# A change to a kernel

A Trainium2 kernel in raw Bass. Each change is traced through the code before it is run; then its result is given, and at the end why.

## The inputs

From the reference program:

~~~python
D_MODEL = 1024
BATCH = 1
SEQ = 512
DEPTH = 1
CHUNK = 64
N_META = 16
PAD = CHUNK - N_META
A_KDIM = 128
A_HEADS = D_MODEL // A_KDIM
A_FDIM = A_HEADS * A_KDIM
A_WIDTH = D_MODEL // 2
A_VDIM = A_WIDTH // A_HEADS
POOL_WINDOWS = (2, 4, 8, 16)
B_GROUPS = 4
B_WIDTH = D_MODEL // 2
B_GDIM = B_WIDTH // B_GROUPS
N_BRANCH = 2
SPLITS = (A_FDIM, 2 * A_FDIM, 2 * A_FDIM + A_WIDTH, 2 * A_FDIM + 2 * A_WIDTH,
          2 * A_FDIM + 2 * A_WIDTH + B_WIDTH, 2 * A_FDIM + 2 * A_WIDTH + B_WIDTH + D_MODEL)
IN_COLS = 2 * A_FDIM + 2 * A_WIDTH + B_WIDTH + N_BRANCH * D_MODEL
D_FF = ((8 * D_MODEL // 3 + 127) // 128) * 128
CONV_W = 3
EPS = 1e-6
DEPTH_2 = 2
HEAD_DIM = 64
N_Q_HEADS = 12
N_KV_HEADS_A = 4
N_MEM_HEADS = 4
N_MEM = 256
MIX_WIDTH = (N_Q_HEADS + N_MEM_HEADS) * HEAD_DIM
W_IN_A = (N_Q_HEADS + 2 * N_KV_HEADS_A + N_MEM_HEADS) * HEAD_DIM
W_IN_B = (3 * N_Q_HEADS + N_MEM_HEADS) * HEAD_DIM
WINDOW = 128
BLOCK = 128
GRID_W = 64
NA_ROWS_MAX = 8
NA_COLS = 16
def setup_inputs(seed=0):
    out = dict(first_inputs(seed))
    for name, value in second_inputs(seed + 1).items():
        if name != "x":
            out[name + "_2"] = value
    return out
def setup_inputs(seed=0):
    import zlib
    import numpy as np
    out = dict(_drawn_inputs(seed))
    spreads = {}
    factors = {'b_f': 8.0,
     'head_norm_g': 2.733,
     'conv_b': 8.0,
     'norm_mix_2': 6.479,
     'norm_ffn_2': 2.726,
     'norm_mem_2': 8.0,
     'norm_final_2': 2.875,
     'sink_a_2': 4.831}
    for name, (base, spread) in spreads.items():
        noise = np.random.default_rng([zlib.crc32(name.encode()), seed]).standard_normal(out[name].shape)
        drawn = base * np.exp(spread * noise) if base else spread * noise
        out[name] = __import__('jax').numpy.asarray(drawn.astype(out[name].dtype))
    for name, factor in factors.items():
        out[name] = (out[name] * factor).astype(out[name].dtype)
    return out
~~~

## The kernel

This version passes the check below. Parts that the changes do not touch are left out, as marked.

~~~python
from contextlib import ExitStack
import concourse.bass as bass
from concourse import mybir
from concourse.alu_op_type import AluOpType as ALU
ACT = mybir.ActivationFunctionType
AX = mybir.AxisListType
F32 = mybir.dt.float32
F32R = mybir.dt.float32r
U8 = mybir.dt.uint8
P = 128
D = 1024
KD = D // P
# ... lines 13 to 25 left out
PADC = 16
# ... lines 27 to 32 left out
QH = 12
KVA = 4
MH = 4
AH = QH + MH
NMEM = 256
# ... lines 38 to 44 left out
    at, n = {}, 0
# ... lines 46 to 48 left out
        at[name] = n
# ... lines 50 to 53 left out
    at, n = {}, 0
    for name, width in (("ident", P), ("ones", P), ("eps", 1), ("slopes", QH), ("pair_ones", P), ("restart", T1),
                        ("first_counts", 64)):
        at[name] = n
# ... lines 58 to 60 left out
def build(nc, t):
    pc, cc = columns(), constant_columns()
    ctx = ExitStack()
    with ctx:
# ... lines 65 to 67 left out
        def sb(at, name, shape, dt=F32):
# ... lines 69 to 93 left out
        at = [region]
# ... lines 95 to 98 left out
        pin = sb(at, "pin", [P, 4, PADC + T1])
# ... lines 100 to 102 left out
        at = [first_rows]
# ... lines 104 to 111 left out
        at = [scratch]
# ... lines 113 to 120 left out
        at = [scratch + 5 * 4 * T1]
# ... lines 122 to 124 left out
        at = [region + 2 * HEADS * 4 * T1]
        mix_hi = sb(at, "mix_hi", [P, KD, T1], F32R)
        mix_lo = sb(at, "mix_lo", [P, KD, T1], F32R)
        at = [region]
# ... lines 129 to 139 left out
        at = [k_lo_unused]
# ... lines 141 to 148 left out
        at = [scratch + 5 * 4 * T1]
# ... lines 150 to 159 left out
        at = [region]
# ... lines 161 to 174 left out
        at = [fixed[0] - 2 * 4 * KD * T1]
        ls_third = sb(at, "ls2", [P, 4, 3 * P])
        last_bias = sb(at, "bias2", [P, 3 * NMEM])
        bias = [(first_bias, sb([(spare_bias, early_con)[l]], f"bias1_{l}", [P, 3 * NMEM]), last_bias)
# ... lines 179 to 181 left out
        pin_hi, pin_lo = ([sb([region + slot * 4 * T1], f"pin_{kind}{g}", [P, T1], F32R) for g, slot in enumerate(slots)]
                          for kind, slots in (("hi", (3, 1, 11, 6)), ("lo", (7, 2, 5, 15))))
        at = [scratch]
        lf = sb(at, "lf", [P, T1])
        kk = sb(at, "kk", [P, T1])
        A = sb(at, "A", [P, T1])
# ... lines 188 to 207 left out
        def late(x):
            return x[:, QLO:T1]
# ... lines 210 to 247 left out
        const_loaded, late_loaded = sem("const_loaded"), sem("late")
# ... lines 249 to 261 left out
        pools = stage("pool", "step", "ready", "sum", "free")
        mx = stage("mx", "clear", "ln", "scan", "sub", "exp", "mul_r", "mul_l", "k", "kd_sub", "kd_exp", "log_k", "less", "qe_exp",
                   "qe", "turn", "score_read", "minus_ref", "kdt", "meta", "states", "vh", "o", "o_read")
        oas = stage("oa", "sq", "inv", "scaled", "z", "hi", "lo", "last_lo", "pin_lo", "sum")
# ... lines 266 to 271 left out
            def at(self, name, count):
                return self.sems[name], count + self.base[name]
# ... lines 274 to 284 left out
        late_counts = {"z": 0, "z_hi": KD, "z_lo": KD, "sq": KD, "acc": KD + 1, "sum": 1, "root": 1, "inv": 6, "wide": 1,
                       "copied": 1}
        twice = {**late_counts, "sq": 2 * KD, "acc": 2 * KD + 2, "root": 2, "inv": 15, "wide": 2}
        n2, norm_a0, norm_f0, norm_a1, norm_f1 = rounds("late", late_counts, twice, late_counts,
# ... lines 289 to 291 left out
        ffn_counts = {"conv": 6 * FH, "sig": 2 * FH, "si": 2 * FH, "g": 2 * FH, "hi": 2 * FH, "lo": 2 * FH}
        f1, *ffn2 = rounds("ffn", ffn_counts, {**ffn_counts, "conv": 0}, {**ffn_counts, "conv": 0})
        masks_ready = sem("masks_ready")
        mem_loaded, mem_step, mem_turned = sem("mem_loaded"), sem("mem_step"), sem("mem_turned")
        mem_hi, mem_lo = sem("mem_hi"), sem("mem_lo")
        mem_keys, mem_values = sem("mem_keys"), sem("mem_values")
        att_counts = {"mk_hi": 1, "mk_lo": 1, "scaled": 10, "q_hi": 10, "q_lo": 10, "va": 1, "vd": 1, "v23": 1, "s": 4 * AH, "ls": 4 * AH, "neg": AH, "exp": 4 * AH, "t": 4 * AH,
                      "pa": 3 * AH, "pd": AH, "y": AH, "sum": QH, "inv": AH, "out": AH, "bias": QH,
                      "turned": KD, "hi": KD, "lo": KD}
        ATT_START = {"s": 12, "ls": 12, "t": 12, "pa": 1, "pd": 1, "y": 2, "out": 3, "bias": 3}
        atts = rounds("att", {**att_counts, "bias": 0}, {**att_counts, "sum": 0, "scaled": 14, "q_hi": 14, "q_lo": 14, "va": 2, "vd": 2}, start=ATT_START)
        last = stage("last", "sq", "acc", "z", "turned", "rows", "add", "sum", "root", "inv", "out_dve", "out_pool", "out_act")
        ones_set = sem("ones_set")
        rpb_loaded = [sem(f"rpb_loaded{i}") for i in range(3)]
        att_loaded, out_sent = sem("att_loaded"), sem("out_sent")
        STREAM = [("qf", 16, UNIT), ("v", 4, UNIT), ("pinog", 8, UNIT), ("gates", 16, UNIT), ("branch", 8, UNIT),
                  ("out", 8, UNIT)]
# ... lines 309 to 339 left out
        def z_tile(x, k, tokens):
            return late(x[:, k, :]) if tokens == CONV else x[:, k, 0:tokens]
# ... lines 342 to 361 left out
        def ls(r, b):
# ... lines 363 to 429 left out
        def _(sp):
            sp.dma_start(con[:, 0:P], t["constants"][:, 0:P]).then_inc(ident_loaded, 16)
            sp.dma_start(meta_rows[:, :], t["meta_tokens"]).then_inc(meta_loaded, 16)
            def load(n, s, src, kt=KD, width=P):
                sp.wait_ge(lo_done, n + 1)
                sp.dma_start(raw[s][:, 0:kt * width].rearrange("p (k c) -> p k c", k=kt), src)\
# ... lines 436 to 438 left out
            for c in range(CHUNKS):
                sp.dma_start(x_rows[:, c, :], t["x"][0, c * P:(c + 1) * P, :]).then_inc(x_loaded[c], 16)
                if c == 0:
                    load(n, 0, cols(w_in, 0))
                    sp.dma_start(par[:, :], t["parameters"]).then_inc(par_loaded, 16)
            load(n + 1, 1, cols(w_in, D))
            sp.dma_start(con[:, P:], t["constants"][:, P:]).then_inc(const_loaded, 16)
            with sp.Fori(0, HEADS - 1) as h:
                load(n + 2 * h + 2, 0, cols(w_in, h * P + P))
                load(n + 2 * h + 3, 1, cols(w_in, h * P + (D + P)))
            sp.dma_start(mask_rows[:, :], t["level_masks"]).then_inc(late_loaded, 16)
            sp.dma_start(pool_w[:, :, :], t["w_pool"][0].rearrange("g c d -> c g d")).then_inc(late_loaded, 16)
            for i in range(4):
                load(UNITS["v"] + i, i % 2, cols(w_in, 2 * D, 2, 2 * i, 512), 2, 512)
            for first, c0 in ((0, 2 * D + 2 * WIDTH), (4, 2 * D + WIDTH)):
                with sp.Fori(0, 2) as i:
# ... lines 455 to 457 left out
            with sp.Fori(0, HEADS) as h:
# ... lines 459 to 462 left out
            for name, w in (("branch", w_branch), ("out", t["w_out"][0])):
                with sp.Fori(0, 4) as i:
# ... lines 465 to 467 left out
            def ffn(tag, w_up, w_down):
                for b, half in enumerate("ab"):
                    if tag == "" and b == 1:
                        sp.wait_ge(used, UNITS["up_a"] + 2)
                        sp.dma_start(mem_rows[:, :, :], t["mem_2"][0].rearrange("(c p) d -> p c d", p=P))\
                          .then_inc(mem_loaded, 16)
                        sp.dma_start(att_con[:, :], t["attention_constants"]).then_inc(att_loaded, 16)
                    with sp.Fori(0, FH) as j:
# ... lines 476 to 481 left out
                    with sp.Fori(0, 4) as i:
# ... lines 483 to 485 left out
            def downs_and_memory():
                w_down = t["w_down"][0]
                for u, (kind, m) in enumerate(MERGED):
# ... lines 489 to 493 left out
                    if m % 4 < 2:
                        load(n, s, cols(w, m % 4 * P))
                    else:
                        load(n, s, cols(w, MH * HD, 4, 4 * (m % 2), MH * HD), 4, MH * HD)
            ffn("", t["w_up"][0], t["w_down"][0])
            def bias_load(h, r):
                sp.wait_ge(*atts[1].at("bias", h - 2))
                sp.dma_start(rpb_raw[r][:, :], t["rpb"][bass.ds(h, 1), :, :].rearrange("o q x -> (o q) x"))\
                  .then_inc(rpb_loaded[r], 16)
            for l in range(2):
                w = (t["w_in_a_2"], t["w_in_b_2"])[l][0]
                qkw = (QH + (KVA, QH)[l]) * HD
                vw = (KVA, QH)[l] * HD
                n = UNITS[f"qk{l}"]
                for i in range(qkw // (2 * P)):
                    if l == 1 and 2 <= i < 5:
                        sp.wait_ge(used, n + 2)
# ... lines 511 to 521 left out
                if l == 1:
                    with sp.Fori(0, QH // 3 - 1) as g:
                        for r in range(3):
                            bias_load(3 * g + (3 + r), r)
                with sp.Fori(0, 3) as i:
# ... lines 527 to 529 left out
            for c in range(CHUNKS):
                sp.wait_ge(last[("out_dve", "out_pool")[c % 2]], c // 2 + 1)
                sp.wait_ge(last["out_act"], c + 1)
                sp.dma_start(t["out"][0, c * P:(c + 1) * P, :], out_rows[:, c, :]).then_inc(out_sent, 16)
            sp.wait_ge(out_sent, 16 * CHUNKS)
        @block.gpsimd
        def _(pool):
# ... lines 537 to 540 left out
            for name, count in ATT_START.items():
                pool.nop().then_inc(atts[0][name], count)
# ... lines 543 to 551 left out
            pool.memset(pin[:, :, 0:PADC], 0.0).then_inc(pools["step"], 1)
# ... lines 553 to 556 left out
            for g, w in enumerate(WINDOWS):
                pool.wait_ge(ps_free[g % 2], FREED["pinog"][g % 2] + 2 + g // 2)
                src, lag = pin[:, g, :], 1
                for r in range(g + 1):
                    dst = (pool_a, pool_b)[r % 2]
                    pool.wait_ge(pools["step"], steps)
                    pool.tensor_tensor(dst[:, lag:], src[:, lag:], src[:, 0:PADC + T1 - lag], ALU.add)\
# ... lines 564 to 568 left out
                pool.tensor_tensor(src[:, PADC:PADC + 16], src[:, PADC:PADC + 16], con[:, c0:c0 + 16], ALU.mult)\
                    .then_inc(pools["step"], 1)
                pool.tensor_scalar(src[:, PADC + 16:], src[:, PADC + 16:], 1.0 / w, 1.0, ALU.mult, ALU.mult)\
# ... lines 572 to 574 left out
                pool.tensor_tensor(pin[:, g, PADC:], src[:, PADC:], pin[:, g, PADC:], ALU.subtract)\
                    .then_inc(pools["ready"], 1)
                pool.wait_ge(pools["ready"], g + 1)
            def low(src, hi, lo, done):
                pool.tensor_tensor(lo, src, hi.bitcast(F32), ALU.subtract).then_inc(done, 1)
            for p in range(3):
                pool.wait_ge(oas["hi"], p + 5)
                low(late(qf[:, 4 * p, :]), late(z_hi[:, p, :]), late(z_lo[:, p, :]), oas["lo"])
            with pool.Fori(0, 4) as i:
                for s in range(2):
                    m = 2 * i + s
                    pool.wait_ge(brs["hi"], m + 1)
                    low(late(zt[s]), late(mix_hi[:, m, :]), late(mix_lo[:, m, :]), brs["lo"])
# ... lines 588 to 596 left out
            for x, heads in ((v_tok, QH), (mv, MH)):
# ... lines 598 to 600 left out
            for l in range(2):
                s = atts[l]
                pool.wait_ge(att_loaded, 16)
                pool.wait_ge(*s.at("q_lo", (9, 13)[l]))
                def biases(h, g, r):
                    pool.wait_ge(rpb_loaded[r], 16 * g + 16)
                    pool.wait_ge(*s.at("ls", 4 * h - 8))
                    for v in range(3):
                        mask = att_con[:, 3 * P + 4 * HB * v:3 * P + 4 * HB * (v + 1)]
                        x = pool.tensor_tensor(
                            blocked(bias[l][r][:, v * NMEM:(v + 1) * NMEM]), blocked(rpb_raw[r][:, :]),
                            mask.rearrange("p (n o c) -> p n o c", o=1, c=HB).to_broadcast([P, 4, GRID_R, HB]),
                            ALU.add)
                    x.then_inc(s["bias"], 1)
# ... lines 615 to 623 stand in the diff
            for half in range(2):
                c = 2 * half + 1
                pool.wait_ge(last["inv"], 6 * half + 6)
                done = (DONE, 4 * P)[half]
# ... lines 628 to 630 left out
        def _(act):
            def split_hi(n, s, width=UNIT):
                act.wait_ge(w_loaded[s], (n - s) * 8 + 16)
                act.wait_ge(used, n + 1)
                act.activation(w_hi[s][:, 0:width], raw[s][:, 0:width], ACT.Copy).then_inc(hi_done, 1)
# ... lines 636 to 644 left out
            def x_copy(k):
                act.wait_ge(n1["lo"], k + 2)
                act.activation(H[:, k, META:], z_bank(k), ACT.Copy).then_inc(x_copied["act"], 1)
# ... lines 648 to 650 left out
            act.activation(H[:, :, 0:META], ps[0][:, 1, 0:KD * META].rearrange("p (k t) -> p k t", k=KD), ACT.Copy)\
# ... lines 652 to 656 left out
            act.activation(zx_hi[:, :, 0:META], z_meta[:, :, :], ACT.Copy).then_inc(n1["hi"], 1)
# ... lines 658 to 674 left out
            act.activation(row_scale[:, 0:KEYS + P], ps[3][:, 0, 0:KEYS + P], ACT.Copy).then_inc(n1["factor"], 1)
            act.activation(row_scale[:, KEYS + P:], ps[3][:, 1, 0:P], ACT.Copy).then_inc(n1["factor"], 1)
# ... lines 677 to 685 left out
            def late_scale(s, tokens, into=row_scale):
                act.wait_ge(*s.at("wide", 1))
                act.activation(shaped(tokens, into), psv(tokens, 3), ACT.Copy).then_inc(s["copied"], 1)
            n = UNITS["qf"]
            def qf_step(h):
                split_hi(n + 2 * h + 2, 0)
                act.wait_ge(used, n + 2 * h + 3)
                act.activation(two(late(sig)), out516(0), ACT.Sigmoid).then_inc(qs["sig"], 1)
# ... lines 694 to 697 left out
            def raw_step(h):
# ... lines 699 to 704 left out
                act.activation(late(sig), late(qf[:, 2 * h, :]), ACT.Sigmoid).then_inc(qs["sig"], 1)
# ... lines 706 to 719 left out
            def logarithms(h):
                act.wait_ge(mx["scan"], h + 1)
                act.activation(lf[:, :], qf[:, 2 * h + 1, :], ACT.Ln, scale=lbc[:, 1, h:h + 1],
                               bias=lbc[:, 0, h:h + 1]).then_inc(mx["ln"], 1)
            def keys(h):
                if h:
                    act.wait_ge(mx["turn"], 10 * (h - 1) + 2)
                act.activation(kk[:, 0:KEYS], qf[:, 2 * h + 1, 0:KEYS], ACT.Identity, scale=lbc[:, 2, h:h + 1],
                               bias=lbc[:, 1, h:h + 1])
                act.activation(chunked(kk[:, KEYS:], 2), chunked(qf[:, 2 * h + 1, KEYS:], 2)[:, :, ::-1], ACT.Identity,
                               scale=lbc[:, 2, h:h + 1], bias=lbc[:, 1, h:h + 1]).then_inc(mx["k"], 1)
            def log_keys(h):
# ... lines 732 to 734 left out
                act.activation(chunked(B[:, KEYS:], 2), last_keys(), ACT.Ln, bias=tiny[:, :]).then_inc(mx["log_k"], 1)
# ... lines 736 to 749 left out
            act.activation(V0[:, :], ps[1][0:META, 0, :], ACT.Copy).then_inc(ps_free[1], 1)
            act.activation(V[:, 0:2, :], ps[2][:, :, :], ACT.Copy).then_inc(vs["act"], 1)
            split_hi(n + 5, 1)
            n = UNITS["pinog"]
            with act.Fori(0, 2) as i:
                for s in range(2):
                    split_hi(n + 2 * i + s + 2, s)
                    act.wait_ge(used, n + 2 * i + s + 3)
                    act.activation(two(pin[:, 2 * i + s, PADC:]), out528(s), ACT.Copy).then_inc(ps_free[s], 1)
# ... lines 759 to 762 left out
            def key_decays(h):
                act.wait_ge(mx["less"], h + 1)
                for g in range(2):
                    act.activation(kd[:, g * META:(g + 1) * META], B[:, 0:META], ACT.Exp,
                                   bias=A[:, META - 1 - g:META - g])
                for c in range(3):
                    lo = META + c * P
                    ends = B[:, lo:lo + P]
                    x = act.activation(kd[:, 2 * META + c * P:2 * META + (c + 1) * P], ends if c < 2 else ends[:, ::-1],
                                       ACT.Exp, bias=A[:, lo + P - 1:lo + P])
                x.then_inc(mx["kd_exp"], 1)
            def last_decays(h):
                x, half = x_of(h, 6)[:, :], P // 2
                act.activation(minus_ref[:, :], A[:, META + half - 1:META + 3 * P + half:P], ACT.Copy, scale=-1.0)\
                   .then_inc(mx["minus_ref"], 1)
                act.wait_ge(mx["turn"], 10 * h + turn_of(3) + 2)
                for c in range(CHUNKS):
                    lo, to = META + c * P, c % 2 * P + c // 2 * half
                    first = B[:, lo:lo + half]
                    act.activation(x[:, to:to + half], first if c < 2 else first[:, ::-1], ACT.Exp,
                                   bias=A[:, lo + half - 1:lo + half])
                act.wait_ge(mx["minus_ref"], h + 1)
                for c in range(CHUNKS):
                    lo = META + c * P + half
                    e = act.activation(x[:, 2 * P + c * half:2 * P + (c + 1) * half], A[:, lo:lo + half], ACT.Exp,
                                       bias=minus_ref[:, c:c + 1])
                e.then_inc(mx["exp"], 1)
            def take_last(h):
                act.wait_ge(mx["turn"], 10 * h + turn_of(6) + 2)
                act.wait_ge(mx["score_read"], 9 * h + 10)
                for g in range(2):
                    rows = slice(g * VD, (g + 1) * VD)
                    x = act.activation(sc[rows, :].rearrange("p (g c s j) -> p g c s j", g=2, c=2, s=2)[:, g, :, 1, :],
                                       ps[2][rows, turn_of(6) % 2, 0:SEQ // 2].rearrange("p (c g j) -> p c g j", c=2, g=2)
                                       [:, :, g, :], ACT.Copy)
# ... lines 798 to 805 left out
            for j in range(4):
# ... lines 807 to 813 left out
                act.activation(two(late(og_sigma[s])), out516(s), ACT.Sigmoid).then_inc(og_sig, 1)
# ... lines 815 to 817 left out
            def head(h):
# ... lines 819 to 828 left out
                act.activation(two(late(gates[:, h, :])), out516(0), ACT.Copy).then_inc(ps_free[0], 1)
# ... lines 830 to 832 left out
                act.activation(vh[:, :, :], V[:, :, h * VD:(h + 1) * VD], ACT.Copy).then_inc(mx["vh"], 1)
                act.activation(vh0[:, :], V0[:, h * VD:(h + 1) * VD], ACT.Copy).then_inc(mx["vh"], 1)
                if h in POOL_HEADS:
                    g = POOL_HEADS.index(h)
                    act.wait_ge(pools["sum"], g + 1)
                    act.activation(two(late(pin[:, g, PADC:])), out516(0), ACT.Identity, scale=vec("pool_scale", g))\
# ... lines 839 to 844 stand in the diff
                expo(h, 5)
                last_decays(h)
                if h + 1 < HEADS:
                    keys(h + 1)
# ... lines 849 to 858 stand in the diff
                    split_hi(n + 2 * h + 3, 1)
            def taken(p):
                act.wait_ge(mx["o"], 2 * p + 3)
                act.activation(chunked(qf[:, 4 * p, META:], CHUNKS)[:, ::2, :], chunked(ps[3][:, 0, 0:2 * P], 2),
                               ACT.Copy).then_inc(mx["o_read"], 1)
                for g in range(2):
                    act.activation(chunked(qf[g * VD:(g + 1) * VD, 4 * p, META:], CHUNKS)[:, 1::2, :],
                                   chunked(ps[3][(1 - g) * VD:(2 - g) * VD, 0, 2 * P:], 2),
                                   ACT.Copy).then_inc(mx["o_read"], 1)
                act.activation(qf[:, 4 * p, QLO:META], ps[3][:, 1, 96:96 + META - QLO], ACT.Copy).then_inc(mx["o_read"], 1)
            def squared(p):
                act.wait_ge(mx["o_read"], O_READS * (p + 1) + 1)
                act.activation(late(qf[:, 4 * p + 1, :]), late(qf[:, 4 * p, :]), ACT.Square).then_inc(oas["sq"], 1)
            def inverse(p, i):
                act.wait_ge(oas["sum"], p + 1)
                act.activation(two(late(qf[:, 4 * p + 2, :])), out516(i), ACT.Ln, scale=1.0 / VD, bias=eps)\
                   .then_inc(pools["free"], 1)
                act.wait_ge(pools["free"], (4, 6, 7, 8)[p])
                act.activation(late(qf[:, 4 * p + 2, :]), late(qf[:, 4 * p + 2, :]), ACT.Exp, scale=-0.5).then_inc(oas["inv"], 1)
# ... lines 878 to 882 left out
            for p in range(3):
                act.wait_ge(oas["z"], p + 1)
                act.activation(late(z_hi[:, p, :]), late(qf[:, 4 * p, :]), ACT.Copy).then_inc(oas["hi"], 1)
# ... lines 886 to 890 left out
            act.wait_ge(oas["z"], 4)
            act.activation(late(z_hi[:, 3, :]), late(qf[:, 12, :]), ACT.Copy).then_inc(oas["hi"], 1)
            n = UNITS["branch"]
            for i in range(4):
                for s in range(2):
                    m = 2 * i + s
                    act.activation(late(gates[:, m, :]), late(gates[:, m, :]), ACT.Sigmoid).then_inc(brs["sig"], 1)
                    act.activation(late(gates[:, HEADS + m, :]), late(gates[:, HEADS + m, :]), ACT.Sigmoid)\
# ... lines 899 to 901 left out
                    act.activation(late(mix_hi[:, m, :]), late(zt[s]), ACT.Copy).then_inc(brs["hi"], 1)
            def residual_squares(name, tokens, sems, g=None, g2=None, order=None):
                n, freed = UNITS[name], FREED[name]
                def one(m, s, width):
                    if sems:
                        act.wait_ge(ps_free[s], freed[s] + 2 + m // 2)
                        hi, x, square = z_tile(z_hi, m, tokens), h_tile(tokens, m), sq[s][:, 0:tokens]
                        if order:
# ... lines 910 to 916 left out
                            act.activation(hi, z, ACT.Copy).then_inc(sems["z_hi"], 1)
# ... lines 918 to 981 left out
            def last_squares():
# ... lines 983 to 1004 left out
                for half in range(2):
                    lo = half * HALF_SEQ
                    act.wait_ge(last["add"], half + 1)
# ... lines 1008 to 1021 left out
            def ffn(tag, tokens, s, norm, own, before=None, between=None, **scales):
                for b, half in enumerate("ab"):
# ... lines 1024 to 1027 left out
                    def body(j, width, first=False):
# ... lines 1029 to 1042 left out
                        act.activation(g_hi[:, j, 0:tokens], gv[:, 0:tokens], ACT.Copy).then_inc(s["hi"], 1)
# ... lines 1044 to 1060 left out
            def layer(l):
# ... lines 1062 to 1111 left out
                def exps(h, r, memory, blocks):
                    for b in blocks:
                        lo, width = span(memory, b, l)
                        act.activation(ls(r, b)[:, lo:lo + width], ls(r, b)[:, lo:lo + width], ACT.Exp,
                                       bias=neg_max[r][:, b:b + 1])\
# ... lines 1117 to 1125 left out
                def step(h, r, n_, g):
# ... lines 1127 to 1132 left out
                    if mid:
                        act.wait_ge(*s.at("neg", h))
                        if l == 0 and not memory:
                            act.activation(sink_exp[(h - 1) % 4][:, :], neg_max[(r + 2) % 3][:, :], ACT.Exp,
                                           bias=vec("sink", h - 1))
# ... lines 1138 to 1168 left out
        def _(dve):
# ... lines 1170 to 1183 left out
                dve.tensor_tensor(yy, y, y, ALU.mult).then_inc(n1["inv"], 1)
                dve.wait_ge(n1["inv"], 3)
                dve.tensor_tensor(f, yy, v, ALU.mult).then_inc(n1["inv"], 1)
                dve.wait_ge(n1["inv"], 4)
                dve.tensor_scalar(f, f, -0.5, 1.5, ALU.mult, ALU.add).then_inc(n1["inv"], 1)
                dve.wait_ge(n1["inv"], 5)
                dve.tensor_tensor(better, y, f, ALU.mult).then_inc(n1["inv"], 1)
# ... lines 1191 to 1206 left out
            dve.tensor_tensor_reduce(x_product[:, :], x_rows[:, CHUNKS - 1, :], x_rows[:, CHUNKS - 1, :], 1.0, 0.0,
                                     ALU.mult, ALU.add, stat[:, 6, CHUNKS:CHUNKS + 1]).then_inc(n1["sq_last"], 1)
            dve.wait_ge(n1["sq"], 4)
            dve.wait_ge(n1["sq_last"], 1)
            dve.tensor_scalar(stat[:, 0, 0:5], stat[:, 6, 0:5], 1.0 / D, EPS, ALU.mult, ALU.add).then_inc(n1["inv"], 1)
# ... lines 1212 to 1219 left out
            dve.tensor_tensor(lbc[:, 0, :], lb0, lbc[:, 2, :], ALU.subtract).then_inc(lb_step, 1)
            dve.tensor_tensor(lbc[:, 1, :], lb1, lbc[:, 2, :], ALU.subtract).then_inc(lb_step, 1)
            def norm_inverse(s, tokens):
                n, width = pieces(tokens)
                v, root, y, yy, f, better = (stat[0:width, i, 0:n] for i in range(6))
                dve.wait_ge(*s.at("sum", 1))
                dve.tensor_scalar(v, ps[2][0:width, 0, 0:n], 1.0 / D, EPS, ALU.mult, ALU.add).then_inc(s["inv"], 1)
# ... lines 1227 to 1229 left out
                dve.tensor_tensor(yy, y, y, ALU.mult).then_inc(s["inv"], 1)
                dve.wait_ge(*s.at("inv", 3))
                dve.tensor_tensor(f, yy, v, ALU.mult).then_inc(s["inv"], 1)
                dve.wait_ge(*s.at("inv", 4))
                dve.tensor_scalar(f, f, -0.5, 1.5, ALU.mult, ALU.add).then_inc(s["inv"], 1)
                dve.wait_ge(*s.at("inv", 5))
                dve.tensor_tensor(better, y, f, ALU.mult).then_inc(s["inv"], 1)
                dve.wait_ge(*s.at("wide", 1))
            def late_mean(s, tokens):
                n, width = pieces(tokens)
                dve.wait_ge(*s.at("sum", 1))
                dve.tensor_scalar(stat[0:width, 0, 0:n], ps[2][0:width, 0, 0:n], 1.0 / D, EPS, ALU.mult, ALU.add)\
                   .then_inc(s["inv"], 1)
            def late_inverse(s, tokens, row=0, done=1, roots=1):
# ... lines 1244 to 1248 left out
                dve.tensor_tensor(yy, y, y, ALU.mult).then_inc(s["inv"], 1)
                dve.wait_ge(*s.at("inv", done + 2))
                dve.tensor_tensor(f, yy, v, ALU.mult).then_inc(s["inv"], 1)
                dve.wait_ge(*s.at("inv", done + 3))
                dve.tensor_scalar(f, f, -0.5, 1.5, ALU.mult, ALU.add).then_inc(s["inv"], 1)
                dve.wait_ge(*s.at("inv", done + 4))
                dve.tensor_tensor(better, y, f, ALU.mult).then_inc(s["inv"], 1)
            n = UNITS["qf"]
            dve.wait_ge(n1["factor"], 2)
            for h in range(RAW_HEADS):
# ... lines 1259 to 1268 left out
                dve.tensor_tensor(query, query, late(sig), ALU.mult).then_inc(qs["q"], 1)
# ... lines 1270 to 1278 left out
            with dve.Fori(RAW_HEADS, HEADS) as h:
                split_lo(n + 2 * h + 2, 0)
                dve.wait_ge(qs["sig"], h + 1)
                dve.tensor_tensor(two(late(qf[:, 2 * h, :])), out516(0), two(late(sig)), ALU.mult).then_inc(ps_free[0], 1)
                split_lo(n + 2 * h + 3, 1)
            def scan(h):
                dve.wait_ge(mx["ln"], h + 1)
                dve.tensor_tensor_scan(A[:, :], restart, lf[:, :], 0.0, ALU.mult, ALU.add).then_inc(mx["scan"], 1)
            def less_decay(h):
                dve.wait_ge(mx["scan"], h + 2)
                dve.wait_ge(mx["log_k"], h + 1)
                dve.tensor_tensor(B[:, :], B[:, :], A[:, :], ALU.subtract).then_inc(mx["less"], 1)
# ... lines 1291 to 1294 left out
            dve.tensor_tensor(lbc[:, 0, :], lbc[:, 2, :], lbc[:, 3, :], ALU.add).then_inc(lb_step, 1)
# ... lines 1296 to 1300 left out
            dve.tensor_scalar(lbc[:, 1, :], lbc[:, 0, :], -1.0, 1.0, ALU.mult, ALU.add).then_inc(lb_step, 1)
            dve.tensor_scalar(lbc[:, 2, :], lbc[:, 0, :], 1.0, -1.0, ALU.mult, ALU.add).then_inc(lb_step, 1)
# ... lines 1303 to 1318 left out
            def sub(h, l):
# ... lines 1320 to 1325 left out
                dve.tensor_tensor(queries_of(x[:, :], l), aright, ref, ALU.subtract)
                first_keys, last_keys_ = keys_of(x[:, :], l)
                dve.tensor_tensor(first_keys, first_left(A[:, :], l)[1], first_left(B[:, :], l)[0], ALU.add)
                dve.tensor_tensor(last_keys_, last_left(A[:, :], l)[1], last_left(B[:, :], l)[0], ALU.add)\
                   .then_inc(mx["sub"], 1)
            def gated(j):
                s = j % 2
                dve.wait_ge(og_sig, j + 1)
                dve.tensor_tensor(two(late(og[:, j, :])), out516(s), two(late(og_sigma[s])), ALU.mult)\
# ... lines 1335 to 1354 left out
            def head(h):
# ... lines 1356 to 1369 left out
                       .then_inc(mx["score_read"], 1)
                if h:
                    sub(h, 2)
                mul_right(0)
# ... lines 1374 to 1384 stand in the diff
                    pair = slice(g * 2 * P, (g + 1) * 2 * P)
                    x = dve.tensor_tensor(chunked(sc[:, pair], 2), chunked(ps[2][:, 0, pair], 2),
                                          (ident, ident[:, ::-1])[g].rearrange("p (c t) -> p c t", c=1)
                                          .to_broadcast([P, 2, P]), ALU.mult)
# ... lines 1389 to 1396 left out
                take(h, 2)
                sub(h, 5)
                mul_right(4)
                take(h, 3)
# ... lines 1401 to 1406 stand in the diff
                dve.copy_predicated(sc0[:, 2:4], meta_mask, ps[3][0:META, 1, 3:7][:, ::3][:, ::-1]).then_inc(mx["meta"], 1)
                dve.wait_ge(mx["turn"], 10 * h + 8)
                dve.wait_ge(mx["qe_exp"], 2 * h + 2)
                dve.tensor_copy(st[:, 0, :], ps[2][:, 0, 0:VD]).then_inc(mx["states"], 1)
                for c in range(1, 4):
                    dve.wait_ge(mx["states"], 3 * h + c)
                    x = dve.scalar_tensor_tensor(st[:, c, :], st[:, c - 1, :], dec[:, c - 1:c],
                                                 ps[2][:, 0, c * VD:(c + 1) * VD], ALU.mult, ALU.add)
# ... lines 1415 to 1428 left out
            def scaled_pair(p):
                tile = late(qf[:, 4 * p, :])
                dve.wait_ge(oas["inv"], p + 1)
                dve.scalar_tensor_tensor(tile, tile, vec("head_g", p), late(qf[:, 4 * p + 2, :]),
                                         ALU.mult, ALU.mult).then_inc(oas["scaled"], 1)
                dve.wait_ge(oas["scaled"], p + 1)
                dve.tensor_tensor(tile, tile, late(og[:, p, :]), ALU.mult).then_inc(oas["z"], 1)
# ... lines 1436 to 1440 left out
            dve.wait_ge(oas["hi"], 8)
            dve.tensor_tensor(late(z_lo[:, 3, :]), late(qf[:, 12, :]), late(z_hi[:, 3, :]).bitcast(F32), ALU.subtract)\
               .then_inc(oas["last_lo"], 1)
            n = UNITS["branch"]
            def mixed(m, s, early=False):
                dve.wait_ge(used, n + m + 3)
                dve.wait_ge(brs["sig"], 2 * m + 2)
                dve.tensor_tensor(two(late(ta)), out516(2 * s), two(late(gates[:, m, :])), ALU.mult).then_inc(brs["a"], 1)
                dve.tensor_tensor(two(late(tb)), out516(2 * s + 1), two(late(gates[:, HEADS + m, :])), ALU.mult)\
# ... lines 1450 to 1454 left out
                dve.tensor_tensor(late(zt[s]), late(ta), late(tb), ALU.add).then_inc(brs["mixed"], 1)
# ... lines 1456 to 1462 left out
            def residual(name, tokens, sems, g=None, twice=False, order_in=None, order_out=None):
# ... lines 1464 to 1468 left out
                def add(m, s, i):
# ... lines 1470 to 1475 left out
                    dve.tensor_tensor(tile, tile, more, ALU.add).then_inc(ps_free[s], 1)
# ... lines 1477 to 1515 left out
            def memory_split():
                for k in range(KD):
                    dve.wait_ge(mem_hi, k + 1)
                    dve.scalar_tensor_tensor(mz_lo[:, k, :], turned_memory(k), vec("mem_g", k),
                                             mz_hi[:, k, :].bitcast(F32), ALU.mult, ALU.subtract).then_inc(mem_lo, 1)
            def merged_residual():
# ... lines 1522 to 1526 left out
                    dve.tensor_tensor(stat[:, 11, 0:4], stat[:, 5, 0:4], stat[:, 5, 0:4], ALU.mult).then_inc(s["inv"], 1)
# ... lines 1528 to 1540 left out
                for u, (kind, m) in enumerate(MERGED):
                    i = m % 2
                    if kind == "down":
                        dve.wait_ge(used, n + u + 3)
                        dve.tensor_tensor(h_tile(SEQ, m), h_tile(SEQ, m), psv(SEQ, i), ALU.add).then_inc(ps_free[i], 1)
# ... lines 1546 to 1567 left out
            def last_residual():
                n = UNITS["down1_b"]
                dve.memset(acc[:, 0:SEQ], 0.0).then_inc(last["acc"], 1)
                for m in range(KD - 1):
                    s = m % 2
                    dve.wait_ge(used, n + m + 3)
                    dve.tensor_tensor(H[:, m, META:], H[:, m, META:], psv(SEQ, s), ALU.add).then_inc(ps_free[s], 1)
                    dve.wait_ge(last["sq"], m + 1)
                    dve.wait_ge(last["acc"], m + 1)
                    dve.tensor_tensor(acc[:, 0:SEQ], acc[:, 0:SEQ], sq[s][:, 0:SEQ], ALU.add).then_inc(last["acc"], 1)
                    if m < 6:
                        split_lo(n + m + 2, s, SLOT)
                for half in range(2):
# ... lines 1581 to 1583 left out
                    dve.tensor_tensor(tile, tile, ps[1][:, half, 0:HALF_SEQ], ALU.add).then_inc(last["add"], 1)
                    dve.wait_ge(last["add"], half + 1)
# ... lines 1586 to 1590 left out
                    dve.wait_ge(last["sum"], half + 1)
                    dve.tensor_scalar(v.rearrange("p (b o) -> p b o", o=1), ps[0][:, :, half:half + 1], 1.0 / D, EPS, ALU.mult, ALU.add).then_inc(last["inv"], 1)
# ... lines 1593 to 1595 left out
                    dve.tensor_tensor(yy, y, y, ALU.mult).then_inc(last["inv"], 1)
                    dve.wait_ge(last["inv"], done + 3)
                    dve.tensor_tensor(f, yy, v, ALU.mult).then_inc(last["inv"], 1)
                    dve.wait_ge(last["inv"], done + 4)
                    dve.tensor_scalar(f, f, -0.5, 1.5, ALU.mult, ALU.add).then_inc(last["inv"], 1)
                    dve.wait_ge(last["inv"], done + 5)
                    dve.tensor_tensor(better, y, f, ALU.mult).then_inc(last["inv"], 1)
# ... lines 1603 to 1606 left out
            def ffn(tag, tokens, s, norm, own, before=None, between=None, **scales):
                for b, half in enumerate("ab"):
# ... lines 1609 to 1612 left out
                    def body(j, width, first=False):
# ... lines 1614 to 1621 left out
                        if tag == "":
# ... lines 1623 to 1629 left out
                            dve.scalar_tensor_tensor(cv[1][:, 0:SEQ], ub[:, 3:3 + SEQ], w[1], cv[0][:, 0:SEQ],
                                                     ALU.mult, ALU.add).then_inc(s["conv"], 1)
                            dve.wait_ge(*s.at("conv", 3 * jj + 2))
                            dve.scalar_tensor_tensor(cv[2][:, 0:SEQ], ub[:, 2:2 + SEQ], w[0], cv[1][:, 0:SEQ],
                                                     ALU.mult, ALU.add).then_inc(s["conv"], 1)
# ... lines 1635 to 1653 left out
                    if b == 0:
# ... lines 1655 to 1658 left out
                        if tag == "":
                            dve.wait_ge(*s.at("hi", FH))
                            dve.tensor_tensor(g_lo[:, FH - 1, 0:tokens], gv[:, 0:tokens],
                                              g_hi[:, FH - 1, 0:tokens].bitcast(F32), ALU.subtract).then_inc(s["lo"], 1)
# ... lines 1663 to 1676 left out
            def layer(l):
                s = atts[l]
# ... lines 1679 to 1687 left out
                def rest_heads(m):
# ... lines 1689 to 1696 left out
                    if l and (m < first_key or m >= first_key + keys):
                        for to, of in TURNED:
                            done = dve.tensor_tensor(lo[:, :, to], tile[:, :, of], hi[:, :, to].bitcast(F32), ALU.subtract)
                    else:
                        done = dve.tensor_tensor(lo, tile, hi.bitcast(F32), ALU.subtract)
# ... lines 1702 to 1706 left out
                for m in range(2 * pairs):
# ... lines 1708 to 1718 left out
                    if m == 4:
                        dve.wait_ge(*s.at("mk_hi", 1))
                        dve.tensor_tensor(mk_lo[:, :, :], mk_raw[:, MH * l:MH * l + MH, :], mk_hi[:, :, :].bitcast(F32),
                                          ALU.subtract).then_inc(s["mk_lo"], 1)
# ... lines 1723 to 1735 left out
                if l == 0:
                    dve.wait_ge(att_loaded, 16)
                def scored(h, b):
                    dve.wait_ge(*s.at("s", 4 * h + (b + 1)))
                def biased(h, r, b, h_):
                    lo, width = span(False, b, l)
                    at_ = (0, NMEM, NMEM, 2 * NMEM)[b]
                    added = bias[l][r][:, at_:at_ + width] if l else att_con[:, lo:lo + width]
                    dve.tensor_tensor_reduce(ls(r, b)[:, lo:lo + width], banks(r + b)[:, 0:width], added,
                                             1.0 if l else slope(h_), 3 * NEG, ALU.add, ALU.max,
                                             row_max[r][:, b:b + 1]).then_inc(s["ls"], 1)
                def largest(h, r, b, h_):
                    def pairs_of(x):
                        return x.rearrange("p (j k) -> p j k", j=2)
                    dve.tensor_tensor_reduce(pairs_of(ls(r, b)[:, 0:NMEM]), pairs_of(banks(r + b)[:, 0:NMEM]),
                                             ones.rearrange("p (o k) -> p o k", o=1).to_broadcast([P, 2, P]),
                                             1.0, 3 * NEG, ALU.mult, ALU.max, row_max[r][:, b:b + 1])\
                       .then_inc(s["ls"], 1)
                def copy(h, memory, b):
# ... lines 1755 to 1757 left out
                    dve.tensor_copy(pts[h % 2][b][:, 0:width], spread(h + b)[:, 0:width]).then_inc(s["pd"], 1)
                def negated(h, r):
                    if l == 0:
                        dve.scalar_tensor_tensor(neg_max[r][:, :], row_max[r][:, :], vec("sink", h), minus[:, :],
                                                 ALU.max, ALU.mult).then_inc(s["neg"], 1)
                    else:
                        dve.scalar_tensor_tensor(neg_max[r][:, :], row_max[r][:, :], -2.0, row_max[r][:, :],
                                                 ALU.mult, ALU.add).then_inc(s["neg"], 1)
                def front_blocks(h, blocks):
                    if l:
                        dve.wait_ge(*s.at("bias", h + 1))
                    dve.wait_ge(*s.at("q_lo", 2 * pairs))
                    for b in blocks:
                        scored(h, b)
                        biased(h, h, b, h)
                    if 3 in blocks:
                        dve.wait_ge(*s.at("ls", 4 * h + 4))
                        negated(h, h)
                def turned_lo(k):
                    dve.wait_ge(*s.at("hi", k + 1))
                    dve.tensor_tensor(mix_lo[:, k, 0:SEQ], turn_bank(k), mix_hi[:, k, 0:SEQ].bitcast(F32),
                                      ALU.subtract).then_inc(s["lo"], 1)
                def step(h, r, n_, g):
                    banded, front, back, done = n_ < QH, n_ < AH, 2 <= n_ < AH + 2, n_ >= 4
                    back_memory = n_ - 2 >= QH
                    rb = (r + 1) % 3
                    summed = biased if banded else largest
                    if front:
                        dve.wait_ge(*s.at("t", 4 * h - 8))
                        if banded and l:
                            dve.wait_ge(*s.at("bias", h + 1))
                        scored(h, 0)
                    if front:
                        summed(h, r, 0, n_)
                        scored(h, 1)
                        summed(h, r, 1, n_)
                    if done:
                        y = chunked(y_bank(h - 4), 4)
# ... lines 1796 to 1798 left out
                        if l == 0 and n_ - 4 < QH:
                            dve.tensor_tensor(total, sums, sink_exp[h % 4][:, :].rearrange("p (c o) -> p c o", o=1), ALU.add)\
                               .then_inc(s["sum"], 1)
                            dve.wait_ge(*s.at("sum", h - 3))
# ... lines 1803 to 1813 left out
                    if n_ == AH + 1:
# ... lines 1815 to 1817 left out
                    if n_ == AH + 1:
                        turned_lo(1)
                        turned_lo(2)
                    if front:
                        summed(h, r, 3, n_)
                        dve.wait_ge(*s.at("ls", 4 * h + 4))
                        if banded:
                            negated(h, r)
                        else:
                            dve.scalar_tensor_tensor(neg_max[r][:, :], row_max[r][:, :], -2.0, row_max[r][:, :],
                                                     ALU.mult, ALU.add).then_inc(s["neg"], 1)
# ... lines 1829 to 1847 left out
                head_steps(dve, step, 2, AH + 4)
# ... lines 1849 to 1859 left out
        def _(pe):
# ... lines 1861 to 1943 left out
            def norm_sum(s, tokens):
# ... lines 1945 to 1949 left out
                x.then_inc(s["sum"], 1)
# ... lines 1951 to 2531 left out
~~~

## The check

Each version is built for the chip and then run in the instruction-level simulator with its race detector on. The run must end, and the outputs must be finite and agree with the reference within bounds. A version can fail by a data race, a semaphore race, a deadlock, NaN or inf, wrong values, a read of memory that it has not written, or a refusal by the build. The simulator fills memory that was never written with NaN and refuses most reads of bytes that still belong to an earlier tile.

## Change 1, to the kernel above

~~~diff
--- before.py
+++ after.py
@@ -615,9 +615,10 @@
                 if l:
                     biases(0, 0, 0)
                     biases(1, 0, 1)
+                    biases(2, 0, 2)
                 pool.wait_ge(used, UNITS[f"out{l}"] + 2)
                 if l:
-                    for h in range(2, QH):
+                    for h in range(3, QH):
                         biases(h, h // 3, h % 3)
                 ffn_low(ffn2[l], SEQ)
             pool.wait_ge(last["rows"], KD - 1)
@@ -839,6 +840,10 @@
                        .then_inc(pools["free"], 1)
                 elif h in NORM_HEADS:
                     inverse(NORM_HEADS.index(h), 0)
+                if h in (5, 7):
+                    act.wait_ge(oas["z"], (h - 3) // 2)
+                    for g in (h - 5, h - 4):
+                        act.activation(late(pin_hi[g]), late(pin[:, g, PADC:]), ACT.Copy).then_inc(oas["hi"], 1)
                 act.wait_ge(mx["turn"], 10 * h + 7)
                 act.activation(kdt[0:META, 0, :], ps[2][0:META, 1, 0:P], ACT.Copy).then_inc(mx["kdt"], 1)
                 act.activation(kdt[:, 1:, :], chunked(ps[2][:, 1, P:], 3), ACT.Copy).then_inc(mx["kdt"], 1)
@@ -849,10 +854,6 @@
                     logarithms(h + 1)
                 if h + 1 < HEADS:
                     log_keys(h + 1)
-                if h in (4, 6):
-                    act.wait_ge(oas["z"], h // 2 - 1)
-                    for g in (h - 4, h - 3):
-                        act.activation(late(pin_hi[g]), late(pin[:, g, PADC:]), ACT.Copy).then_inc(oas["hi"], 1)
                 act.wait_ge(used, n + 2 * h + 4)
                 act.activation(two(late(gates[:, HEADS + h, :])), out516(1), ACT.Copy).then_inc(ps_free[1], 1)
                 if h + 1 < HEADS:
@@ -1374,11 +1375,6 @@
                 mul_right(1)
                 if h:
                     split_lo(n + 2 * h + 1, 1)
-                if h in (5, 7):
-                    for g in (h - 5, h - 4):
-                        dve.wait_ge(oas["hi"], g + 1)
-                        dve.tensor_tensor(late(pin_lo[g]), late(pin[:, g, PADC:]), late(pin_hi[g]).bitcast(F32),
-                                          ALU.subtract).then_inc(oas["pin_lo"], 1)
                 dve.wait_ge(mx["o"], h + 1)
                 dve.wait_ge(mx["turn"], 10 * h + 2)
                 for g in range(2):
@@ -1401,6 +1397,11 @@
                 mul_right(5)
                 if h - 1 in NORM_HEADS:
                     scaled_pair(NORM_HEADS.index(h - 1))
+                if h in (5, 7):
+                    for g in (h - 5, h - 4):
+                        dve.wait_ge(oas["hi"], g + 1)
+                        dve.tensor_tensor(late(pin_lo[g]), late(pin[:, g, PADC:]), late(pin_hi[g]).bitcast(F32),
+                                          ALU.subtract).then_inc(oas["pin_lo"], 1)
                 dve.wait_ge(mx["turn"], 10 * h + 7)
                 if h == 0:
                     dve.wait_ge(mx["clear"], 1)
~~~

### Trace

1. Hunks in order.
   - GpSimd: `biases(2, 0, 2)` moves ahead of `pool.wait_ge(used, UNITS[f"out{l}"] + 2)`, for l = 1 only. It reads `rpb_raw[2]` and `att_con`, writes `bias[1][2]` and increments `bias`.
   - ScalarE: the `pin_hi` copies go from the end of heads 4 and 6 to the middle of heads 5 and 7 (`oas["z"]`, `oas["hi"]`).
   - VectorE: the `pin_lo` subtractions go from after `mul_right(1)` to after `scaled_pair` in heads 5 and 7 (`oas["pin_lo"]`).

2. Do the GpSimd bias counts keep their order? Old calls run h = 0, 1, then 2..11; new calls run 0, 1, 2, then 3..11. Twelve increments, same order, with g = h // 3 and r = h % 3 giving (0, 2) for h = 2. VectorE's `bias` wait of `h + 1` still means head h. This closes on the loop itself.

3. Can the early call hang? It waits `rpb_loaded[2]` at 16 and `ls` at 4*2 - 8 = 0, which with the round's base means the previous layer's scores are done. `bias_load(h, r)` for h = 5 waits `bias` at 3, which this call now delivers sooner. The first loads into `rpb_raw` lie in omitted SP lines around `if l == 1 and 2 <= i < 5:`, whose three trips match three raw tiles. Their printed gate is `used` at `n + 2`, the start of layer 1's projections, and not a later attention step. No cycle appears in the printed lines.

4. Who owns the bytes of `bias[1][2]`? The list is `(first_bias, sb([(spare_bias, early_con)[l]], ...), last_bias)`, so r = 0 and r = 1 have separate early places, while r = 2 is `last_bias`. That tile follows `ls_third` at `at = [fixed[0] - 2 * 4 * KD * T1]`. The area is two [P, KD, T1] fp32 tiles wide, immediately below `fixed[0]`. `ls_third` takes 4*384*4 = 6144 bytes and `last_bias` 768*4 = 3072, so `last_bias` covers bytes 6144 to 9215 of that area. A tile is 4*8*T1 bytes. With T1 = 16 + 512 = 528 (PADC plus `chunked` layout, `META` 16) it is 16,896 bytes, so both sit in the first of the two tiles. Two KD-by-T1 fp32 tiles match the shape of a hi/lo activation pair such as `z_hi` and `z_lo`; their declaration is omitted.

5. Does anything else hold the write until those bytes are free? `used` is waited elsewhere as `used, n + m + 3` for the result of unit m, so `UNITS["out1"] + 2` means every unit before `out1` has been consumed by TensorE: layer 1's projections. That wait separated r = 0 and 1, with their own space, from the first write of r = 2. Head 2 is also the first use of `ls_third`, through `head_steps(dve, step, 2, ...)`.

6. Might the preceding waits imply it? GpSimd holds `q_lo` at 13 of the 14 in `"q_lo": 14`. One query/key tile is still unfinished by that count, and it says nothing of the value units that count in `va`/`vd`. `ls` at base 0 is layer 0 work. `rpb_loaded[2]` is a DMA count gated near the start of the projections. None covers the last projection's reads of its activations. The Trainium skill's overview says engines run in parallel and synchronize only through semaphores, so GpSimd's `tensor_tensor` into `last_bias` may land while TensorE still reads a moving operand there. The suspicion does not close: the write is unordered with the remaining projection reads.

7. ScalarE move. h = 5 gives `oas["z"]` ≥ 1 and g = 0, 1; h = 7 gives ≥ 2 and g = 2, 3. The former heads 4 and 6 gave the same thresholds and g. VectorE had to reach those values without ScalarE's next head, so waiting later adds no cycle. The `hi` counts 1..4 still precede those of `for p in range(3)`, which want p + 5.

8. Slots: `pin_hi` uses 3, 1, 11, 6 and `pin_lo` 7, 2, 5, 15. Slot 15 is `qf` of head 7 (2*7 + 1), read by `logarithms(7)` and `keys(7)` in head 6, ahead of the `hi` ≥ 4 that VectorE awaits. Slot 6 is the inverse tile of p = 1, free after z ≥ 2. These close.

9. VectorE move: the subtraction waits `hi` at g + 1, produced by ScalarE before its own `turn` wait of 10h + 7. VectorE takes it before its own wait of 10h + 7, so the producer is not behind it. TensorE's reads of `pin_lo` are omitted, and no printed line makes them conflict.

10. Forecast: the pin moves keep their handshakes. The hoisted head-2 bias loses the only wait that releases `last_bias`'s bytes from the layer-1 projections. The first failure expected is a write-after-read race on SBUF between GpSimd and TensorE. The omitted tile declaration leaves a little doubt; wrong values would be the weaker outcome.

Verdict before the run: it fails with a data race (chance of passing: 7 in 100).

### Result

The version failed with a data race.

~~~text
RaceCondition: Single-core race (core 0)
WRITE(bias2_145) without proper synchronization with prior op READ(z_hi_64) which is PE instruction #8670, but this WRITE is only synchronized with PE instructions through #8651.
Prior Instruction I-12691 :  PE Matmult out=[dt.float32@ps1_set:[[1024, 128], [1, 512]]] in=[dt.float32r@z_hi_64_set+1056:[[4224, 128], [1, 512]], dt.float32r@w_lo1_62_set+256:[[1408, 128], [1, 128]]] start_tensor_calc=False stop_tensor_calc=False tile_size=(128, 128) tile_position=(0, 0) 
Current Instruction I-1124 :  PL TensorTensor wait:S[att_ls]>=76 out=[dt.float32@bias2_145_set:[[768, 128], [1, 256]]] in=[dt.float32@rpb_raw2_128_set:[[256, 128], [1, 256]], dt.float32@att_con_112_set+384:[[480, 128], [8, 4], [0, 8], [1, 8]]] op=AluOpType.add 
~~~

## Why change 1 failed

Another version passed the same check. Against the failing version (the hunks that bear on the fault; 5 others are left out):

~~~diff
--- before.py
+++ after.py
@@ -607,18 +607,16 @@
                     pool.wait_ge(*s.at("ls", 4 * h - 8))
                     for v in range(3):
                         mask = att_con[:, 3 * P + 4 * HB * v:3 * P + 4 * HB * (v + 1)]
-                        x = pool.tensor_tensor(
+                        pool.tensor_tensor(
                             blocked(bias[l][r][:, v * NMEM:(v + 1) * NMEM]), blocked(rpb_raw[r][:, :]),
                             mask.rearrange("p (n o c) -> p n o c", o=1, c=HB).to_broadcast([P, 4, GRID_R, HB]),
-                            ALU.add)
-                    x.then_inc(s["bias"], 1)
+                            ALU.add).then_inc(s["bias"], 1)
                 if l:
                     biases(0, 0, 0)
                     biases(1, 0, 1)
-                    biases(2, 0, 2)
                 pool.wait_ge(used, UNITS[f"out{l}"] + 2)
                 if l:
-                    for h in range(3, QH):
+                    for h in range(2, QH):
                         biases(h, h // 3, h % 3)
                 ffn_low(ffn2[l], SEQ)
             pool.wait_ge(last["rows"], KD - 1)
~~~

In layer 1 the added `biases(2, 0, 2)` runs before `pool.wait_ge(used, UNITS[f"out{l}"] + 2)`. With r = 2 its output is `last_bias`, placed after `ls_third` from `at = [fixed[0] - 2 * 4 * KD * T1]`.

The message's row of 4224 over KD = 8 gives T1 = 528. `ls_third` takes 4*384*4 = 6144 bytes, so the v = 0 write covers bytes 6144 to 7167 of that area. The matmul reads 512 fp32 columns of `z_hi` from element 1056, which are bytes 4224 to 6271. If `z_hi` starts the area (its declaration is left out), they share bytes 6144 to 6271, which agrees with the reported pair.

The printed `att_ls>=76` is 12 + 64 + 0: layer 0's scores, not layer 1's projections. The `q_lo` wait of 13 likely gives the PE position #8651; the read is #8670.

In the kernel before the change, the `used` wait stood before every r = 2 write. The repair deletes the early call and restarts the loop at `range(2, QH)`; this orders the write and is a cure. The rule comes from the message; the Trainium skill's overview also calls unsynchronized concurrent access a real hazard. On a chip the projection could read bias values as activations (not run).

The trace in hindsight. Steps 4 to 6 decided it: `last_bias` lies in the z pair's area, only the `used` wait freed it, and none of the remaining waits covers TensorE's last reads. The guess that the area holds `z_hi` is confirmed by the message.

Step 4's "PADC plus `chunked` layout" is false: `pin` is `[P, 4, PADC + T1]`, so PADC is outside T1. The 528 itself stands, as META 16 plus 512, and matches 4224 / 8. The other byte sums and counts recount correctly.

Step 7's "VectorE had to reach those values without ScalarE's next head" follows from the printed old waits on `oas["z"]`, which stood before ScalarE's next head in a version that passed. Its "adds no cycle" and step 9 lean on lines left out. Five hunks of the passing version are left out, so whether it keeps both pin moves is not shown, and its result does not settle those doubts.

To carry over. When a write is hoisted above a semaphore wait, find which bytes the destination shares with older tiles, and check that a remaining wait covers their last reader on every engine, TensorE's projection reads included.
